# A change to a kernel

A Trainium2 kernel in Tile. Each change is traced through the code before it is run; then its result is given, and at the end why.

## The inputs

From the reference program:

~~~python
D_MODEL = 1024
BATCH = 1
SEQ = 512
DEPTH = 2
GRID_W = 64
CTX_LEN = 256
ROPE_THETA = 10000.0
EPS = 1e-6
Q_BLOCK = 128
MLA_HEADS = 4
MLA_Q_RANK = 256
MLA_KV_RANK = 128
MLA_NOPE = 64
MLA_ROPE = 32
MLA_V = 64
DIFF_HEADS = 4
DIFF_QK = 32
DIFF_V = 2 * DIFF_QK
GQA_HEADS = 8
GQA_KV_HEADS = 2
GQA_DIM = 64
GQA_GROUP = GQA_HEADS // GQA_KV_HEADS
MIX_WIDTH = MLA_HEADS * MLA_V + DIFF_HEADS * DIFF_V + GQA_HEADS * GQA_DIM
FFN_HIDDEN = -(-8 * D_MODEL // (3 * 256)) * 256
IN_SIZES = (
    MLA_Q_RANK,
    MLA_KV_RANK + MLA_ROPE,
    DIFF_HEADS * 2 * DIFF_QK,
    DIFF_HEADS * 2 * DIFF_QK,
    DIFF_HEADS * DIFF_V,
    GQA_HEADS * GQA_DIM,
    GQA_KV_HEADS * GQA_DIM,
    GQA_KV_HEADS * GQA_DIM,
)
IN_WIDTH = sum(IN_SIZES)
MLA_SCALE = 1.0 / math.sqrt(MLA_NOPE + MLA_ROPE)
DIFF_SCALE = 1.0 / math.sqrt(DIFF_QK)
GQA_SCALE = 1.0 / math.sqrt(GQA_DIM)
kernel_name = "hymba_style_mla_diff_gqa_dit_block"
_drawn_inputs = setup_inputs
def setup_inputs(seed: int = 0) -> dict:
    key = jax.random.key(seed)
    ks = iter(jax.random.split(key, 32))
    def nrm(shape, scale):
        return jax.random.normal(next(ks), shape, jnp.float32) * scale
    def gain(shape):
        return 1.0 + 0.05 * jax.random.normal(next(ks), shape, jnp.float32)
    D = D_MODEL
    return {
        "x": nrm((BATCH, SEQ, D), 1.0),
        "c": nrm((BATCH, D), 1.0),
        "ctx": nrm((BATCH, CTX_LEN, D), 1.0),
        "c_ctx": nrm((D,), 1.0),
        "w_ada": nrm((DEPTH, D, 6 * D), 0.5 * D ** -0.5),
        "b_ada": nrm((DEPTH, 6 * D), 0.01),
        "g_attn_pre": gain((DEPTH, D)),
        "g_attn_post": gain((DEPTH, D)),
        "w_in": nrm((DEPTH, D, IN_WIDTH), D ** -0.5),
        "g_mla_q": gain((DEPTH, MLA_Q_RANK)),
        "w_mla_qb": nrm((DEPTH, MLA_Q_RANK, MLA_HEADS * (MLA_NOPE + MLA_ROPE)), MLA_Q_RANK ** -0.5),
        "g_mla_kv": gain((DEPTH, MLA_KV_RANK)),
        "w_mla_kvb": nrm((DEPTH, MLA_KV_RANK, MLA_HEADS * (MLA_NOPE + MLA_V)), MLA_KV_RANK ** -0.5),
        "lambda_q1": nrm((DEPTH, DIFF_QK), 0.1),
        "lambda_k1": nrm((DEPTH, DIFF_QK), 0.1),
        "lambda_q2": nrm((DEPTH, DIFF_QK), 0.1),
        "lambda_k2": nrm((DEPTH, DIFF_QK), 0.1),
        "g_diff_sub": gain((DEPTH, DIFF_V)),
        "g_gqa_q": gain((DEPTH, GQA_DIM)),
        "g_gqa_k": gain((DEPTH, GQA_DIM)),
        "w_out": nrm((DEPTH, MIX_WIDTH, D), MIX_WIDTH ** -0.5),
        "g_ffn_pre": gain((DEPTH, D)),
        "g_ffn_post": gain((DEPTH, D)),
        "w_ffn_gate": nrm((DEPTH, D, FFN_HIDDEN), D ** -0.5),
        "w_ffn_up": nrm((DEPTH, D, FFN_HIDDEN), D ** -0.5),
        "w_ffn_down": nrm((DEPTH, FFN_HIDDEN, D), FFN_HIDDEN ** -0.5),
    }
def setup_inputs(seed=0):
    import zlib
    import numpy as np
    out = dict(_drawn_inputs(seed))
    spreads = {}
    factors = {'g_attn_pre': 3.248,
     'g_attn_post': 2.794,
     'g_mla_q': 8.0,
     'g_mla_kv': 7.177,
     'lambda_q1': 7.352,
     'lambda_k1': 8.0,
     'lambda_q2': 7.781,
     'lambda_k2': 6.442,
     'g_diff_sub': 3.172,
     'g_gqa_q': 8.0,
     'g_gqa_k': 8.0,
     'g_ffn_post': 2.901}
    for name, (base, spread) in spreads.items():
        noise = np.random.default_rng([zlib.crc32(name.encode()), seed]).standard_normal(out[name].shape)
        drawn = base * np.exp(spread * noise) if base else spread * noise
        out[name] = __import__('jax').numpy.asarray(drawn.astype(out[name].dtype))
    for name, factor in factors.items():
        out[name] = (out[name] * factor).astype(out[name].dtype)
    return out
~~~

## The kernel

This version passes the check below. Parts that the changes do not touch are left out, as marked.

~~~python
import math
from contextlib import ExitStack
import numpy as np
import concourse.bass as bass
import concourse.tile as tile
from concourse import mybir
from concourse._compat import with_exitstack
from concourse.masks import make_identity
F32 = mybir.dt.float32
F32R = mybir.dt.float32r
AF = mybir.ActivationFunctionType
ALU = mybir.AluOpType
AX = mybir.AxisListType
D = 1024
SEQ = 512
CTX = 256
DEPTH = 2
GRID_W = 64
EPS = 1e-6
FF = 2816
NH = FF // 128
NK = D // 128
NL = SEQ // 128
NT = NL + CTX // 128
T = SEQ + CTX
# ... lines 26 to 29 left out
C_DQ, C_DK, C_QM, N1W = 0, 256, 512, 896
C_GQ, C_GK, C_KN, N2W = 0, 512, 640, 896
Y_DIFF, Y_MLA, Y_GQA = 0, 512, 0
W_QA, W_KVA, W_DQ, W_DV, W_GQ, W_GK = 0, 256, 416, 928, 1184, 1696
def _body(nc, tc, es, I, out):
    def pool(name, bufs=1, **kw):
        return es.enter_context(tc.tile_pool(name=name, bufs=bufs, **kw))
    cst = pool("cst")
    stat = pool("stat", 10)
# ... lines 39 to 46 stand in the diff
    mm = nc.tensor.matmul
# ... lines 48 to 57 stand in the diff
    V.memset(mhalf, -0.5)
    sel = cst.tile([128, 2, 2], F32, name="sel")
    V.memset(sel, 0.0)
    V.memset(sel[:, 0, 0:1], 1.0)
    V.memset(sel[:, 1, 1:2], 1.0)
    ropeS = cst.tile([128, NL, 2, 16], F32, name="ropeS")
    ropeL = cst.tile([128, NL, 2, 32], F32, name="ropeL")
    sc = cst.tile([128, 2, NK], F32, name="sc")
    mod_d = [drp.tile([2, 6, D], F32, name=f"mod{l}") for l in range(DEPTH)]
    x_d = [drp.tile([T, D], F32, name=f"xd{i}") for i in range(3)]
    def x_src(stage, t):
        if stage == 0:
            return I["x"][0, t * 128:(t + 1) * 128, :] if t < NL else \
                I["ctx"][0, (t - NL) * 128:(t - NL + 1) * 128, :]
        return x_d[stage - 1][t * 128:(t + 1) * 128, :]
    def split_h(eng, out_h, src):
        if eng == "a":
            A.copy(out=out_h, in_=src)
        elif eng == "g":
            G.tensor_scalar(out=out_h, in0=src, scalar1=1.0, scalar2=0.0, op0=ALU.mult, op1=ALU.add)
        else:
            V.tensor_copy(out=out_h, in_=src)
    def split_l(out_l, src, h, eng="v"):
        e = V if eng == "v" else G
        e.tensor_tensor(out=out_l, in0=src, in1=h.bitcast(F32), op=ALU.subtract)
    def wunit(nk, n, parts, heng, leng="v", scale=None):
        st = ring.tile([128, 1024], F32, tag="st", name="st", bufs=2)
        stv = st[:, :nk * n].rearrange("p (k n) -> p k n", k=nk)
        for c0, c1, src in parts:
# ... lines 87 to 91 left out
        h = ring.tile([128, 1024], F32R, tag="wh", name="wh", bufs=4)
        lo = ring.tile([128, 1024], F32R, tag="wl", name="wl", bufs=4)
        split_h(heng, h[:, :nk * n], st[:, :nk * n])
        split_l(lo[:, :nk * n], st[:, :nk * n], h[:, :nk * n], leng)
        return (h[:, :nk * n].rearrange("p (k n) -> p k n", k=nk),
                lo[:, :nk * n].rearrange("p (k n) -> p k n", k=nk))
    def mm3(ps, a, b, start, stop):
        mm(ps, lhsT=a[0], rhs=b[0], start=start, stop=False)
        mm(ps, lhsT=a[0], rhs=b[1], start=False, stop=False)
        mm(ps, lhsT=a[1], rhs=b[0], start=False, stop=stop)
    def rms_inv(ss, n, width):
        v = stat.tile([128, 16], F32, tag="v", name="v")
        V.tensor_scalar(out=v[:, :n], in0=ss, scalar1=1.0 / width, scalar2=EPS, op0=ALU.mult, op1=ALU.add)
# ... lines 105 to 128 stand in the diff
        for s in range(nstr):
            mm(ps[:2, :], lhsT=sel[:, s, :], rhs=acc[s], start=(s == 0), stop=(s == nstr - 1))
        ada_post(l, v, c0, ps, rowt)
        yield
    def ada_post(l, v, c0, ps, rowt):
        g = {1: "g_attn_pre", 2: "g_attn_post", 4: "g_ffn_pre", 5: "g_ffn_post"}.get(v)
        for h in range(2):
            x0, x1 = c0 + h * 256, c0 + (h + 1) * 256
# ... lines 137 to 140 left out
            if g is not None:
                dma(out=gr, in_=I[g][l, x0:x1].partition_broadcast(2))
                if v in (1, 4):
                    V.scalar_tensor_tensor(out=row, in0=row, scalar=1.0, in1=gr, op0=ALU.add, op1=ALU.mult)
                else:
                    V.tensor_tensor(out=row, in0=row, in1=gr, op=ALU.mult)
            dma2(out=mod_d[l][:, v, x0:x1], in_=row)
    def load_mod(dst, l, s, v):
# ... lines 149 to 215 stand in the diff
        TQ = NQ * 128
        lam_init = 0.8 - 0.6 * math.exp(-0.3 * l)
        N1 = natp.tile([128, NT, N1W], F32, tag="nat", name="N1")
        N2 = natp.tile([128, NT, N2W], F32, tag="nat", name="N2")
        with ExitStack() as sa:
            att = sa.enter_context(tc.tile_pool(name=f"att{l}", bufs=1, reuse_waits="tile"))
            def a_qk(name, dt=F32R):
                return att.tile([128, T], dt, tag="qk", name=name, bufs=4)
            def a_P(name, dt=F32):
                return att.tile([128, T], dt, tag="P", name=name, bufs=5)
            def a_sm(name="sm"):
                return att.tile([128, 512], F32, tag="sm", name=name, bufs=2)
            def a_OT(name):
                return att.tile([128, T], F32, tag="OT", name=name, bufs=3)
            gd = att.tile([128, 64], F32, name="gd")
            ggq = att.tile([128, 64], F32, name="ggq")
            ggk = att.tile([128, 64], F32, name="ggk")
            gmq = att.tile([128, 2], F32, name="gmq")
            gmk = att.tile([128, 1], F32, name="gmk")
            lamt = a_OT("lamt")[:, :128].rearrange("p (i d) -> p i d", i=4)
            kpn = att.tile([128, NT, 32], F32, name="kpn")
# ... lines 237 to 254 left out
            Vg = att.tile([128, 6, 2, 2, 64], F32R, name="Vg")
            def rope(out4, src4, table, t, H, half, tmps):
                t1, t2 = (x[:, :H * 2 * half].rearrange("p (h a d) -> p h a d", h=H, a=2) for x in tmps)
                c = table[:, t, 0, :].unsqueeze(1).unsqueeze(1).to_broadcast([128, H, 2, half])
                s = table[:, t, 1, :].unsqueeze(1).to_broadcast([128, H, half])
                V.tensor_tensor(out=t1, in0=src4, in1=c, op=ALU.mult)
                V.tensor_tensor(out=t2[:, :, 0, :], in0=src4[:, :, 1, :], in1=s, op=ALU.mult)
                V.tensor_tensor(out=t2[:, :, 1, :], in0=src4[:, :, 0, :], in1=s, op=ALU.mult)
                G.tensor_tensor(out=out4[:, :, 0, :], in0=t1[:, :, 0, :], in1=t2[:, :, 0, :], op=ALU.subtract)
                G.tensor_tensor(out=out4[:, :, 1, :], in0=t1[:, :, 1, :], in1=t2[:, :, 1, :], op=ALU.add)
            def rot(ap, H):
                return ap.rearrange("p (h a d) -> p h a d", h=H, a=2)
            if l == 0:
                later = (x for v in (2, 3, 4) for c0 in (0, 512) for x in ada_mac(
# ... lines 269 to 425 stand in the diff
            LAT, CTXP = 0, 1
            def pieces(n):
                return [(0, n)] if n <= 4 else [(0, 3), (3, 6)]
            def prep(name, n, src, w, evac):
                items = []
                for a, b in pieces(n):
                    def f(a=a, b=b):
                        tr = ps_m(name)
                        for t in range(a, b):
                            nc.tensor.transpose(tr[:w, (t - a) * 128:(t - a + 1) * 128], src(t), ident)
                        evac(tr[:w, :(b - a) * 128], slice(a * 128, b * 128))
# ... lines 437 to 446 left out
                return ring.tile([128, 1024], F32R, tag="wh", name=name, bufs=4)
            def r_l(name):
                return ring.tile([128, 1024], F32R, tag="wl", name=name, bufs=4)
# ... lines 450 to 535 left out
                    def f(a=a, b=b):
                        tr = ps_m("trO")
                        for t in range(a, b):
                            nc.tensor.transpose(tr[:, (t - a) * 128:(t - a + 1) * 128], OT[:, t * 128:(t + 1) * 128],
                                                ident)
                        V.tensor_tensor(out=dst[:, a:b],
                                        in0=tr[:, :(b - a) * 128].rearrange("p (t j d) -> p t j d", t=b - a, j=2),
                                        in1=box["ri"][:, :, a:b].rearrange("p j t -> p t j").unsqueeze(3)
                                        .to_broadcast([128, b - a, 2, 64]), op=ALU.mult)
# ... lines 545 to 551 left out
                        ss = stat.tile([128, 16], F32, tag="ss", name="ss")
# ... lines 553 to 613 left out
                    ch, cl = (ring.tile([128, 1024], F32R, tag="st", name=x, bufs=2)[:, :512] for x in ("ch", "cl"))
# ... lines 615 to 690 left out
            while n < N or ready or due:
# ... lines 692 to 723 left out
                for _ in range(-(-len(side) // nl)):
                    side.pop(0)()
                if norms and not side:
                    norms.pop(0)()
                n += 1
# ... lines 729 to 754 stand in the diff
                for k in (2 * u, 2 * u + 1):
                    mm3(p, (yT[t][:, 0, k, :], yT[t][:, 1, k, :]), (w[0][:, k % 2, :], w[1][:, k % 2, :]),
                        k == 0, k == NK - 1)
            for u in range(4):
                w = w_o(u, 0)
                for t in range(NQ):
                    part(banks[t], t, u, w)
# ... lines 762 to 764 left out
            for t in range(NQ):
# ... lines 766 to 769 left out
                if t == 0:
                    gm, am, bm = md[:, 0], md[:, 1], md[:, 2]
                if t == NL:
                    gm, am, bm = md[:, 3], md[:, 4], md[:, 0]
                if t in (0, NL):
                    load_mod(gm, l, s, 2)
                    load_mod(am, l, s, 4)
                    load_mod(bm, l, s, 3)
# ... lines 778 to 783 stand in the diff
            fa = sf.enter_context(tc.tile_pool(name=f"fa{l}", bufs=8, reuse_waits="tile"))
            aT = []
            with ExitStack() as s1:
                f1 = s1.enter_context(tc.tile_pool(name=f"f1{l}", bufs=1, reuse_waits="tile"))
                def f1t(tag, bufs, w=512):
                    return lambda: f1.tile([128, w], F32, tag=tag, name=tag, bufs=bufs)
                later = iter(()) if last else (
# ... lines 791 to 793 left out
                for ch in range(NH // 2):
                    W = []
# ... lines 796 to 799 left out
                    for jj in range(2):
                        j = 2 * ch + jj
                        if j < 8:
                            a = fa.tile([128, T], F32, tag="a", name="a")
                        else:
                            q, r = divmod(j - 8, 7)
                            if r == 0:
# ... lines 807 to 813 stand in the diff
                        else:
                            groups = [[(0, 4)], [(4, 6)]] if j == 0 else [[(0, 4), (4, 6)]]
                        for grp in groups:
                            for gu in range(2):
                                for k in range(NK):
                                    wh, wl = W[gu][k // 4]
                                    w = [x[:, k % 4, jj * 128:(jj + 1) * 128] for x in (wh, wl)]
# ... lines 821 to 832 stand in the diff
                        next(later, None)
                        next(later, None)
                for _ in later:
                    pass
            with ExitStack() as s2:
                f2 = s2.enter_context(tc.tile_pool(name=f"f2{l}", bufs=1, reuse_waits="tile"))
                yh = f2.tile([128, NT, 512], F32, name="yh")
                md = [f2.tile([128, D], F32, name=f"md{i}") for i in range(3)]
                ss0 = stat.tile([128, 8], F32, tag="ss0", name="ss0", bufs=2)
                if not last:
                    hT = new_hT()
                half = NQ // 2
                for hf in range(2):
# ... lines 846 to 857 stand in the diff
                                                                              hf * 512:(hf + 1) * 512])], "a")
                            for kk in range(2):
                                k = 2 * u + kk
                                sps = []
                                for a in range(0, nb, half):
                                    sp = f2.tile([128, 2, T // 2], F32R, tag="sp", name="sp", bufs=4)
                                    w = half * 128
                                    src = aT[k][:, c0 + a * 128:c0 + a * 128 + w]
# ... lines 866 to 879 left out
                        for i, t in enumerate(ts_):
                            for x in ends:
                                prod(i, *x)
                            if hf == 0:
                                half0(acc[i], yh[:, t, :], ss0[:, t:t + 1])
                                continue
                            s = 0 if t < NL else 1
                            if t in (0, NL):
                                load_mod(md[0], l, s, 5)
                                if not last:
# ... lines 890 to 903 stand in the diff
        inv = (np.float32(10000.0) ** (-np.arange(quarter, dtype=np.float32) / np.float32(quarter))).astype(np.float32)
        t = np.arange(SEQ)
        row, col = (t // GRID_W).astype(np.float32), (t % GRID_W).astype(np.float32)
        ang = np.concatenate([row[:, None] * inv, col[:, None] * inv], axis=-1).astype(np.float32)
        cs = np.stack([np.cos(ang), np.sin(ang)], axis=1).astype(np.float32)
        return np.ascontiguousarray(cs.reshape(NL, 128, 2, rot // 2).transpose(1, 0, 2, 3))
# ... lines 910 to 934 left out
~~~

## The check

Each version is built for the chip and then run in the instruction-level simulator with its race detector on. The run must end, and the outputs must be finite and agree with the reference within bounds. A version can fail by a data race, a semaphore race, a deadlock, NaN or inf, wrong values, a read of memory that it has not written, or a refusal by the build. The simulator fills memory that was never written with NaN and refuses most reads of bytes that still belong to an earlier tile. Tile gives a tile its slot at its first write; tiles of one tag take their slots in the order in which the code first writes them, while other ready work may be reordered; a deadlock over slots is found when the kernel is built.

## Change 1, to the kernel above

~~~diff
--- before.py
+++ after.py
@@ -39,8 +39,6 @@
     ring = pool("ring")
     natp = pool("natp", 2)
     arp = pool("arp", 1)
-    psp = pool("psp", 2, space=bass.MemoryType.PSUM)
-    pmp = pool("pmp", 4, space=bass.MemoryType.PSUM)
     drp = pool("drp", 1, space=bass.MemoryType.DRAM)
     dma = nc.sync.dma_start
     dma2 = nc.gpsimd.dma_start
@@ -48,10 +46,17 @@
     V = nc.vector
     A = nc.scalar
     G = nc.gpsimd
+    psum = {}
+    def psum_scope(stack, name, singles, doubles=0):
+        e = stack.enter_context(tc.tile_pool(name=name, bufs=1, reuse_waits="tile", space=bass.MemoryType.PSUM))
+        psum["m"] = lambda n: e.tile([128, 512], F32, tag="m", name=n, bufs=singles)
+        psum["s"] = lambda n: e.tile([128, 1024], F32, tag="s", name=n, bufs=doubles)
     def ps_s(name):
-        return psp.tile([128, 1024], F32, tag="s", name=name)
+        return psum["s"](name)
     def ps_m(name):
-        return pmp.tile([128, 512], F32, tag="m", name=name)
+        return psum["m"](name)
+    gst = ExitStack()
+    psum_scope(gst, "psg0", 8)
     ident = cst.tile([128, 128], F32, name="ident")
     make_identity(nc, ident)
     mhalf = cst.tile([128, 16], F32, name="mhalf")
@@ -105,24 +110,21 @@
         r = stat.tile([128, 16], F32, tag="r", name="r")
         G.tensor_tensor(out=r[:, :n], in0=v[:, :n], in1=mhalf[:, :n], op=ALU.pow)
         return r
-    def ada_native(l, v, c0, rowt, stt):
-        ps = ps_m(f"ada{l}{v}")
-        for k in range(NK):
-            st = stt()
-            dma(out=st, in_=I["w_ada"][l, k * 128:(k + 1) * 128, v * D + c0:v * D + c0 + 512])
-            mm(ps[:2, :], lhsT=sc[:, :, k], rhs=st, start=(k == 0), stop=(k == NK - 1))
-        ada_post(l, v, c0, ps, rowt)
+    def w_ada(l, v, c0, k):
+        return I["w_ada"][l, k * 128:(k + 1) * 128, v * D + c0:v * D + c0 + 512]
+    def mac(acc, st, k):
+        for s, a in enumerate(acc):
+            c = sc[:, s, k:k + 1]
+            if k == 0:
+                V.tensor_scalar(out=a, in0=st, scalar1=c, scalar2=None, op0=ALU.mult)
+            else:
+                V.scalar_tensor_tensor(out=a, in0=st, scalar=c, in1=a, op0=ALU.mult, op1=ALU.add)
     def ada_mac(l, v, c0, nstr, rowt, stt, acct):
         acc = [acct() for _ in range(nstr)]
         for k in range(NK):
             st = stt()
-            dma(out=st, in_=I["w_ada"][l, k * 128:(k + 1) * 128, v * D + c0:v * D + c0 + 512])
-            for s in range(nstr):
-                c = sc[:, s, k:k + 1]
-                if k == 0:
-                    V.tensor_scalar(out=acc[s], in0=st, scalar1=c, scalar2=None, op0=ALU.mult)
-                else:
-                    V.scalar_tensor_tensor(out=acc[s], in0=st, scalar=c, in1=acc[s], op0=ALU.mult, op1=ALU.add)
+            dma(out=st, in_=w_ada(l, v, c0, k))
+            mac(acc, st, k)
             if k in (2, 5):
                 yield
         ps = ps_m("adr")
@@ -149,67 +151,108 @@
         dma(out=dst, in_=mod_d[l][s, v, :].partition_broadcast(128))
     def new_hT():
         return arp.tile([128, 2, NT, NK, 128], F32R, tag="ar", name="hT")
-    def make_hT(hT, t, xt, tmp, a_mod, b_mod):
+    def row_inv(parts, junk):
         ss = stat.tile([128, 16], F32, tag="ss", name="ss")
-        A.activation(out=tmp, in_=xt, func=AF.Square, accum_out=ss[:, 0:1])
-        r = rms_inv(ss[:, 0:1], 1, D)
-        V.scalar_tensor_tensor(out=tmp, in0=xt, scalar=r[:, 0:1], in1=a_mod, op0=ALU.mult, op1=ALU.mult)
-        V.tensor_tensor(out=tmp, in0=tmp, in1=b_mod, op=ALU.add)
-        tr = ps_s("trx")
-        for k in range(NK):
-            nc.tensor.transpose(tr[:, k * 128:(k + 1) * 128], tmp[:, k * 128:(k + 1) * 128], ident)
-        trv = tr.rearrange("p (k n) -> p k n", k=NK)
-        split_h("a", hT[:, 0, t], trv)
-        split_l(hT[:, 1, t], trv, hT[:, 0, t])
+        for i, x in enumerate(parts):
+            A.activation(out=junk[i], in_=x, func=AF.Square, scale=1.0 / 32, accum_out=ss[:, i:i + 1])
+        return mean_inv(ss[:, 0:1], ss[:, 1:2] if len(parts) > 1 else None)
+    def mean_inv(a, b=None):
+        v = stat.tile([128, 16], F32, tag="v", name="v")
+        if b is None:
+            V.tensor_scalar(out=v[:, 0:1], in0=a, scalar1=EPS, scalar2=None, op0=ALU.add)
+        else:
+            V.tensor_scalar(out=v[:, 0:1], in0=a, scalar1=b, scalar2=EPS, op0=ALU.add, op1=ALU.add)
+        r = stat.tile([128, 16], F32, tag="r", name="r")
+        G.tensor_tensor(out=r[:, 0:1], in0=v[:, 0:1], in1=mhalf[:, 0:1], op=ALU.pow)
+        return r
+    def make_hT(hT, t, xs, tmp, a_mod, b_mod, r=None):
+        halves = [slice(0, 512), slice(512, 1024)]
+        if r is None:
+            r = row_inv(xs, [tmp[:, c] for c in halves])
+        for x, c in zip(xs, halves):
+            V.scalar_tensor_tensor(out=tmp[:, c], in0=x, scalar=r[:, 0:1], in1=a_mod[:, c], op0=ALU.mult, op1=ALU.mult)
+            G.tensor_tensor(out=tmp[:, c], in0=tmp[:, c], in1=b_mod[:, c], op=ALU.add)
+        for i in range(2):
+            tr = ps_m("trx")
+            for k in range(4):
+                nc.tensor.transpose(tr[:, k * 128:(k + 1) * 128], tmp[:, (4 * i + k) * 128:(4 * i + k + 1) * 128], ident)
+            trv = tr.rearrange("p (k n) -> p k n", k=4)
+            ks = slice(4 * i, 4 * i + 4)
+            split_h("a", hT[:, 0, t, ks], trv)
+            split_l(hT[:, 1, t, ks], trv, hT[:, 0, t, ks])
     def half0(ps, yh0, ss):
         A.copy(out=yh0, in_=ps)
-        A.activation(out=ps, in_=ps, func=AF.Square, accum_out=ss)
-    def residual(t, ps, yh0, ss0, g_mod, stage, dst, xt, nx):
+        A.activation(out=ps, in_=ps, func=AF.Square, scale=1.0 / 32, accum_out=ss)
+    def residual(t, ps, yh0, ss0, g_mod, stage, dst, xt, nx, fast=False):
         dma(out=xt, in_=x_src(stage, t))
         ss = stat.tile([128, 16], F32, tag="ss", name="ss")
-        A.activation(out=nx[:, 512:1024], in_=ps, func=AF.Square, accum_out=ss[:, 0:1])
-        V.tensor_tensor(out=ss[:, 1:2], in0=ss[:, 0:1], in1=ss0, op=ALU.add)
-        r = rms_inv(ss[:, 1:2], 1, D)
-        V.scalar_tensor_tensor(out=nx[:, 512:1024], in0=ps, scalar=r[:, 0:1], in1=g_mod[:, 512:1024],
-                               op0=ALU.mult, op1=ALU.mult)
-        V.scalar_tensor_tensor(out=nx[:, 0:512], in0=yh0, scalar=r[:, 0:1], in1=g_mod[:, 0:512],
-                               op0=ALU.mult, op1=ALU.mult)
-        G.tensor_tensor(out=nx, in0=nx, in1=xt, op=ALU.add)
-        if dst is not None:
-            dma2(out=dst, in_=nx)
+        A.activation(out=nx[1], in_=ps, func=AF.Square, scale=1.0 / 32, accum_out=ss[:, 0:1])
+        r = mean_inv(ss[:, 0:1], ss0)
+        for i, y in ((1, ps), (0, yh0)):
+            c = slice(512 * i, 512 * (i + 1))
+            V.scalar_tensor_tensor(out=nx[i], in0=y, scalar=r[:, 0:1], in1=g_mod[:, c], op0=ALU.mult, op1=ALU.mult)
+            e = V if fast else G
+            e.tensor_tensor(out=nx[i], in0=nx[i], in1=xt[:, c], op=ALU.add)
+            if dst is not None:
+                dma2(out=dst[:, c], in_=nx[i])
     with ExitStack() as s0:
         e0 = s0.enter_context(tc.tile_pool(name="e0", bufs=1, reuse_waits="tile"))
+        ones = e0.tile([128, 128], F32, name="ones")
+        V.memset(ones, 1.0)
+        selr = e0.tile([2, 2, 128], F32, name="selr")
+        for i in range(2):
+            V.tensor_copy(out=selr[:, i, :], in_=ident[0:2, i:i + 1].to_broadcast([2, 128]))
         crow = e0.tile([16, 128], F32, name="crow")
         dma(out=crow[0:8], in_=I["c"][0].rearrange("(k p) -> k p", p=128))
         dma(out=crow[8:16], in_=I["c_ctx"].rearrange("(k p) -> k p", p=128))
         psc = ps_m("psc")
         nc.tensor.transpose(psc[:, 0:16], crow, ident[:16, :16])
         A.activation(out=sc.rearrange("p s k -> p (s k)"), in_=psc[:, 0:16], func=AF.Silu)
-        def rowt():
-            return e0.tile([128, 768], F32, tag="row", name="row", bufs=4)
-        def stt():
-            return e0.tile([128, 512], F32, tag="st0", name="st0", bufs=6)
-        mac = (x for c0 in (0, 512) for x in ada_mac(0, 1, c0, 2, rowt, stt, lambda: e0.tile(
-            [128, 512], F32, tag="acc0", name="acc0", bufs=2)))
+        def bc(name, src):
+            t = e0.tile([128, D], F32, name=name)
+            dma(out=t, in_=src.partition_broadcast(128))
+            return t
+        am, bm = ([e0.tile([128, D], F32, name=f"{n}{s}") for s in range(2)] for n in "ab")
+        xts, rinv = {}, {}
+        def load_x(t):
+            xts[t] = e0.tile([128, D], F32, tag="x", name="xt", bufs=3)
+            dma(out=xts[t], in_=x_src(0, t))
         for c0 in (0, 512):
-            next(mac)
-            ada_native(0, 0, c0, rowt, stt)
-            next(mac)
-            next(mac)
+            acc = [e0.tile([128, 512], F32, tag="acc0", name="acc0", bufs=3) for _ in range(2)]
+            ps = ps_m("ada")
+            for k in range(NK):
+                for v in (1, 0):
+                    st = e0.tile([128, 512], F32, tag="st0", name="st0", bufs=5)
+                    dma(out=st, in_=w_ada(0, v, c0, k))
+                    if v:
+                        mac(acc, st, k)
+                    else:
+                        mm(ps[:2, :], lhsT=sc[:, :, k], rhs=st, start=(k == 0), stop=(k == NK - 1))
+            if c0 == 0:
+                gb, b1, b0 = bc("gb", I["g_attn_pre"][0]), bc("b1", I["b_ada"][0, D:2 * D]), bc("b0", I["b_ada"][0, 0:D])
+                V.tensor_scalar(out=b1, in0=b1, scalar1=1.0, scalar2=None, op0=ALU.add)
+                load_x(0)
+            c = slice(c0, c0 + 512)
+            row = e0.tile([2, 512], F32, tag="row", name="row", bufs=2)
+            A.copy(out=row, in_=ps[:2, :])
+            for s in range(2):
+                pa = ps_m("adb")
+                mm(pa, lhsT=ones, rhs=acc[s], start=True, stop=True)
+                V.tensor_tensor(out=am[s][:, c], in0=pa, in1=b1[:, c], op=ALU.add)
+                G.tensor_tensor(out=am[s][:, c], in0=am[s][:, c], in1=gb[:, c], op=ALU.mult)
+                pb = ps_m("adb")
+                mm(pb, lhsT=selr[:, s, :], rhs=row, start=True, stop=True)
+                V.tensor_tensor(out=bm[s][:, c], in0=pb, in1=b0[:, c], op=ALU.add)
         dma(out=ropeS, in_=I["rope_s"])
         dma(out=ropeL, in_=I["rope_l"])
         hT = new_hT()
-        for s in range(2):
-            am = e0.tile([128, D], F32, name=f"am{s}", tag="am", bufs=2)
-            bm = e0.tile([128, D], F32, name=f"bm{s}", tag="bm", bufs=2)
-            for t in (range(NL) if s == 0 else range(NL, NT)):
-                xt = e0.tile([128, D], F32, tag="x", name="xt", bufs=3)
-                dma(out=xt, in_=x_src(0, t))
-                if t in (0, NL):
-                    load_mod(am, 0, s, 1)
-                    load_mod(bm, 0, s, 0)
-                tmp = e0.tile([128, D], F32, tag="xtmp", name="xtmp", bufs=2)
-                make_hT(hT, t, xt, tmp, am, bm)
+        for t in range(NT):
+            if t:
+                load_x(t)
+            tmp = e0.tile([128, D], F32, tag="xtmp", name="xtmp", bufs=2)
+            s = 0 if t < NL else 1
+            xs = [xts[t][:, 0:512], xts[t][:, 512:1024]]
+            make_hT(hT, t, xs, tmp, am[s], bm[s])
     for l in range(DEPTH):
         last = l == DEPTH - 1
         NQ = NL if last else NT
@@ -269,157 +312,157 @@
                     0, v, c0, 2, lambda: a_P("row"), lambda: a_qk("ast", F32)[:, :512], a_sm))
             else:
                 later = iter(())
-            def gemm_chunk(parts_of, n, toks, cols_of, evac, side=True, outer=False):
-                def step(ws, u, t, p, c0, c1):
-                    wh, wl = ws[u]
-                    for k in (2 * u, 2 * u + 1):
-                        mm3(p, (hT[:, 0, t, k, :], hT[:, 1, t, k, :]), (wh[:, k % 2, c0:c1], wl[:, k % 2, c0:c1]),
-                            k == 0, k == NK - 1)
-                def done(t, p):
-                    raw = a_OT("raw")[:, :n]
-                    A.copy(out=raw[:, :p.shape[1]], in_=p)
-                    evac(t, raw)
-                    if side:
-                        next(later, None)
-                def bank(i, t, box={}):
-                    c0, c1 = cols_of(t)
-                    if i >= 4:
-                        return ps_m("pin")[:, :c1 - c0], c0, c1
-                    if i % 2 == 0:
-                        box[0] = ps_s("pin")
-                    return box[0][:, i % 2 * 512:i % 2 * 512 + c1 - c0], c0, c1
-                ws = []
-                if outer:
-                    ws = [wunit(2, n, parts_of(u), "a", "g") for u in range(4)]
-                    for t in toks:
-                        c0, c1 = cols_of(t)
-                        p = ps_m("pin")[:, :c1 - c0]
-                        for u in range(4):
-                            step(ws, u, t, p, c0, c1)
-                        done(t, p)
-                    return
-                for u in range(4):
-                    ws.append(wunit(2, n, parts_of(u), "a", "g"))
-                    for i, t in enumerate(toks):
-                        if u == 0:
-                            if i == 0:
-                                banks = []
-                            banks.append(bank(i, t))
-                        step(ws, u, t, *banks[i])
-                        if u == 3:
-                            done(t, banks[i][0])
+            toks = list(range(NT))
             def w_cols(u, c0, c1):
                 return I["w_in"][l, u * 256:(u + 1) * 256, c0:c1]
-            toks = list(range(NT))
+            def rms_rope(x, H, g, t):
+                sq = a_P("rr")[:, 0:H * 64]
+                A.activation(out=sq, in_=x, func=AF.Square)
+                ss = stat.tile([128, 16], F32, tag="ss", name="ss")
+                hd = lambda y: y.rearrange("p (h d) -> p h d", h=H)
+                V.tensor_reduce(out=ss[:, :H], in_=hd(sq), axis=AX.X, op=ALU.add)
+                r = rms_inv(ss[:, :H], H, 64)
+                V.tensor_tensor(out=hd(x), in0=hd(x), in1=r[:, :H].unsqueeze(2).to_broadcast([128, H, 64]), op=ALU.mult)
+                G.tensor_tensor(out=hd(x), in0=hd(x), in1=g.unsqueeze(1).to_broadcast([128, H, 64]), op=ALU.mult)
+                if t < NL:
+                    rope(rot(x, H), rot(x, H), ropeL, t, H, 32, (a_P("rr1"), a_P("rr2")))
+            def evac_gq(t, p):
+                x = N2[:, t, C_GQ:C_GQ + 512]
+                A.copy(out=x, in_=p)
+                rms_rope(x, 8, ggq, t)
+            def evac_v(t, p):
+                pd = p[:, 0:256].rearrange("p (h d) -> p h d", h=4)
+                pg = p[:, 384:512].rearrange("p (h d) -> p h d", h=2)
+                vt, gt = Vd[t // 2][:, t % 2], Vg[:, t]
+                x = N2[:, t, C_GK:C_GK + 128]
+                A.copy(out=x, in_=p[:, 256:384])
+                split_h("a", vt[:, :, 0, :], pd)
+                split_h("a", gt[:, :, 0, :], pg)
+                split_l(vt[:, :, 1, :], pd, vt[:, :, 0, :])
+                split_l(gt[:, :, 1, :], pg, gt[:, :, 0, :])
+                rms_rope(x, 2, ggk, t)
             def evac_a(t, p):
                 ctx_k = last and t >= NL
-                o = 0 if not ctx_k else -160
-                junk = a_P("junk")
+                o = 0 if ctx_k else 160
+                x, y, z = N1[:, t, C_QM:C_QM + 256], N2[:, t, C_KN:C_KN + 128], kpn[:, t, :]
                 ss = stat.tile([128, 16], F32, tag="ss", name="ss")
                 v = stat.tile([128, 16], F32, tag="v", name="v")
                 r = stat.tile([128, 16], F32, tag="r", name="r")
-                A.activation(out=junk[:, 0:128], in_=p[:, 256 + o:384 + o], func=AF.Square, accum_out=ss[:, 1:2])
+                A.copy(out=y, in_=p[:, 0:128])
+                A.copy(out=z, in_=p[:, 128:160])
+                if not ctx_k:
+                    A.copy(out=x, in_=p[:, 160:416])
+                junk = a_P("junk")
+                A.activation(out=junk[:, 0:128], in_=y, func=AF.Square, accum_out=ss[:, 1:2])
                 V.tensor_scalar(out=v[:, 1:2], in0=ss[:, 1:2], scalar1=1.0 / 128, scalar2=EPS,
                                 op0=ALU.mult, op1=ALU.add)
-                lo = 1
                 if not ctx_k:
-                    A.activation(out=junk[:, 128:384], in_=p[:, 0:256], func=AF.Square, accum_out=ss[:, 0:1])
+                    A.activation(out=junk[:, 128:384], in_=x, func=AF.Square, accum_out=ss[:, 0:1])
                     V.tensor_scalar(out=v[:, 0:1], in0=ss[:, 0:1], scalar1=1.0 / 256, scalar2=EPS,
                                     op0=ALU.mult, op1=ALU.add)
-                    lo = 0
+                lo = 1 if ctx_k else 0
                 G.tensor_tensor(out=r[:, lo:2], in0=v[:, lo:2], in1=mhalf[:, lo:2], op=ALU.pow)
                 if not ctx_k:
-                    A.activation(out=N1[:, t, C_QM:C_QM + 256], in_=p[:, 0:256], func=AF.Copy, scale=r[:, 0:1])
-                V.tensor_scalar(out=N2[:, t, C_KN:C_KN + 128], in0=p[:, 256 + o:384 + o], scalar1=r[:, 1:2],
-                                scalar2=None, op0=ALU.mult)
-                pe = p[:, 384 + o:416 + o]
+                    V.tensor_scalar(out=x, in0=x, scalar1=r[:, 0:1], scalar2=None, op0=ALU.mult)
+                V.tensor_scalar(out=y, in0=y, scalar1=r[:, 1:2], scalar2=None, op0=ALU.mult)
                 if t < NL:
-                    rope(rot(kpn[:, t, :], 1), rot(pe, 1), ropeS, t, 1, 16,
-                         (junk[:, 384:416], junk[:, 416:448]))
-                else:
-                    V.tensor_copy(out=kpn[:, t, :], in_=pe)
-            gemm_chunk(lambda u: [(0, 416, w_cols(u, W_QA, W_QA + 416))], 416, toks,
-                       lambda t: (160, 416) if last and t >= NL else (0, 416), evac_a, side=False, outer=True)
-            wq = wunit(2, 384, [(0, 384, I["w_mla_qb"][l])], "a", "g", gmq)
-            wkv = wunit(1, 512, [(0, 512, I["w_mla_kvb"][l])], "a", "g", gmk)
-            def transposed(cols, nt, h_out, l_out, src, scale=None):
-                w = cols[1] - cols[0]
-                tr = ps_s("trq")
-                for t in range(nt):
-                    nc.tensor.transpose(tr[:w, t * 128:(t + 1) * 128], src[:, t, cols[0]:cols[1]], ident)
-                split_h("a", h_out[:w, :nt * 128], tr[:w, :nt * 128])
-                split_l(l_out[:w, :nt * 128], tr[:w, :nt * 128], h_out[:w, :nt * 128])
-            qaT = [(a_qk("qaTh"), a_qk("qaTl")) for _ in range(2)]
-            for k in range(2):
-                transposed((C_QM + k * 128, C_QM + (k + 1) * 128), NQ, qaT[k][0], qaT[k][1], N1)
-            ckT = (a_P("ckTh", F32R), a_P("ckTl", F32R))
-            transposed((C_KN, C_KN + 128), NT, ckT[0], ckT[1], N2)
-            for t in range(NQ):
-                p = ps_m("pqm")[:, :384]
+                    rope(rot(z, 1), rot(z, 1), ropeS, t, 1, 16, (junk[:, 384:416], junk[:, 416:448]))
+            def evac_dqk(t, p):
+                if last and t >= NL:
+                    A.copy(out=N1[:, t, C_DK:C_DK + 256], in_=p)
+                    return
+                x = N1[:, t, C_DQ:C_DQ + 512]
+                A.copy(out=x, in_=p)
+                if t < NL:
+                    rope(rot(x, 16), rot(x, 16), ropeS, t, 16, 16, (a_P("ropa"), a_P("ropb")))
+            def mla_proj(wq, wkv):
+                def transposed(src, c0, nt, hl):
+                    for a in range(0, nt, 3):
+                        b = min(a + 3, nt)
+                        tr = ps_m("trq")
+                        for t in range(a, b):
+                            nc.tensor.transpose(tr[:, (t - a) * 128:(t - a + 1) * 128], src[:, t, c0:c0 + 128], ident)
+                        c = slice(a * 128, b * 128)
+                        split_h("a", hl[0][:, c], tr[:, :(b - a) * 128])
+                        split_l(hl[1][:, c], tr[:, :(b - a) * 128], hl[0][:, c])
+                qaT = [(a_qk("qaTh"), a_qk("qaTl")) for _ in range(2)]
+                ckT = (a_P("ckTh", F32R), a_P("ckTl", F32R))
+                transposed(N2, C_KN, NT, ckT)
                 for k in range(2):
-                    mm3(p, [x[:, t * 128:(t + 1) * 128] for x in qaT[k]], [x[:, k, :] for x in wq], k == 0, k == 1)
-                pv = p.rearrange("p (h d) -> p h d", h=4)
-                qv = N1[:, t, C_QM:C_QM + 384].rearrange("p (h d) -> p h d", h=4)
-                if t < NL:
-                    A.copy(out=qv[:, :, 0:64], in_=pv[:, :, 0:64])
-                    tm = a_OT("ropt")
-                    rope(qv[:, :, 64:96].rearrange("p h (a d) -> p h a d", a=2),
-                         pv[:, :, 64:96].rearrange("p h (a d) -> p h a d", a=2), ropeS, t, 4, 16,
-                         (tm[:, 0:128], tm[:, 128:256]))
-                else:
-                    A.copy(out=qv, in_=pv)
-            for t in range(NT):
-                p = ps_m("pkv")
-                mm3(p, [x[:, t * 128:(t + 1) * 128] for x in ckT], [x[:, 0, :] for x in wkv], True, True)
-                pv = p.rearrange("p (h d) -> p h d", h=4)
-                A.copy(out=N2[:, t, C_KN:C_KN + 256].rearrange("p (h d) -> p h d", h=4), in_=pv[:, :, 0:64])
-                vt = Vm[t // 2][:, t % 2]
-                A.copy(out=vt[:, :, 0, :], in_=pv[:, :, 64:128])
-                split_l(vt[:, :, 1, :], pv[:, :, 64:128], vt[:, :, 0, :])
-            def evac_dqk(t, p):
-                if t < NL:
-                    tm1, tm2 = a_P("ropa"), a_P("ropb")
-                    rope(rot(N1[:, t, C_DQ:C_DQ + 512], 16), rot(p, 16), ropeS, t, 16, 16, (tm1, tm2))
-                elif last:
-                    V.tensor_copy(out=N1[:, t, C_DK:C_DK + 256], in_=p[:, :256])
-                else:
-                    V.tensor_copy(out=N1[:, t, C_DQ:C_DQ + 512], in_=p)
-            gemm_chunk(lambda u: [(0, 512, w_cols(u, W_DQ, W_DQ + 512))], 512, toks,
-                       lambda t: (256, 512) if last and t >= NL else (0, 512), evac_dqk)
-            def rms_rope(dst, p, H, g, t):
-                n = H * 64
-                tm = a_P("rr")
-                sq = tm[:, 0:n]
-                A.activation(out=sq, in_=p, func=AF.Square)
-                ss = stat.tile([128, 16], F32, tag="ss", name="ss")
-                hd = lambda x: x.rearrange("p (h d) -> p h d", h=H)
-                V.tensor_reduce(out=ss[:, :H], in_=hd(sq), axis=AX.X, op=ALU.add)
-                r = rms_inv(ss[:, :H], H, 64)
-                V.tensor_tensor(out=hd(sq), in0=hd(p), in1=r[:, :H].unsqueeze(2).to_broadcast([128, H, 64]),
-                                op=ALU.mult)
-                gb = g.unsqueeze(1).to_broadcast([128, H, 64])
-                if t < NL:
-                    G.tensor_tensor(out=hd(sq), in0=hd(sq), in1=gb, op=ALU.mult)
-                    rope(rot(dst, H), rot(sq, H), ropeL, t, H, 32, (a_P("rr1"), a_P("rr2")))
-                else:
-                    G.tensor_tensor(out=hd(dst), in0=hd(sq), in1=gb, op=ALU.mult)
-            def evac_v(t, p):
-                pd = p[:, 0:256].rearrange("p (h d) -> p h d", h=4)
-                vt = Vd[t // 2][:, t % 2]
-                split_h("v", vt[:, :, 0, :], pd)
-                split_l(vt[:, :, 1, :], pd, vt[:, :, 0, :], "g")
-                pg = p[:, 384:512].rearrange("p (h d) -> p h d", h=2)
-                split_h("v", Vg[:, t, :, 0, :], pg)
-                split_l(Vg[:, t, :, 1, :], pg, Vg[:, t, :, 0, :], "g")
-                rms_rope(N2[:, t, C_GK:C_GK + 128], p[:, 256:384], 2, ggk, t)
-            gemm_chunk(lambda u: [(0, 256, w_cols(u, W_DV, W_DV + 256)), (256, 512, w_cols(u, W_GK, W_GK + 256))],
-                       512, toks, lambda t: (0, 512), evac_v)
-            def evac_gq(t, p):
-                rms_rope(N2[:, t, C_GQ:C_GQ + 512], p, 8, ggq, t)
-            gemm_chunk(lambda u: [(0, 512, w_cols(u, W_GQ, W_GQ + 512))], 512, toks[:NQ],
-                       lambda t: (0, 512), evac_gq)
+                    transposed(N1, C_QM + k * 128, NQ, qaT[k])
+                for t in range(NT):
+                    p = ps_m("pkv")
+                    q = slice(t * 128, (t + 1) * 128)
+                    mm3(p, [x[:, q] for x in ckT], [x[:, 0, :] for x in wkv], True, True)
+                    pv = p.rearrange("p (h d) -> p h d", h=4)
+                    A.copy(out=N2[:, t, C_KN:C_KN + 256].rearrange("p (h d) -> p h d", h=4), in_=pv[:, :, 0:64])
+                    vt = Vm[t // 2][:, t % 2]
+                    split_h("a", vt[:, :, 0, :], pv[:, :, 64:128])
+                    split_l(vt[:, :, 1, :], pv[:, :, 64:128], vt[:, :, 0, :])
+                    if t >= NQ:
+                        continue
+                    p = ps_m("pqm")[:, :384]
+                    for k in range(2):
+                        mm3(p, [x[:, q] for x in qaT[k]], [x[:, k, :] for x in wq], k == 0, k == 1)
+                    x = N1[:, t, C_QM:C_QM + 384]
+                    A.copy(out=x, in_=p)
+                    if t < NL:
+                        pe = x.rearrange("p (h d) -> p h d", h=4)[:, :, 64:96].rearrange("p h (a d) -> p h a d", a=2)
+                        tm = a_P("ropt")
+                        rope(pe, pe, ropeS, t, 4, 16, (tm[:, 0:128], tm[:, 128:256]))
+            chunks = [
+                (512, lambda u: [(0, 512, w_cols(u, W_GQ, W_GQ + 512))], toks[:NQ], None, evac_gq),
+                (512, lambda u: [(0, 256, w_cols(u, W_DV, W_DV + 256)), (256, 512, w_cols(u, W_GK, W_GK + 256))],
+                 toks, None, evac_v),
+                (416, lambda u: [(0, 160, w_cols(u, W_KVA, W_KVA + 160)), (160, 416, w_cols(u, W_QA, W_QA + 256))],
+                 toks, (0, 160), evac_a),
+                (512, lambda u: [(0, 512, w_cols(u, W_DQ, W_DQ + 512))], toks, (256, 512), evac_dqk),
+            ]
+            loads = [lambda c=c, u=u: wunit(2, c[0], c[1](u), "a", "g") for c in chunks for u in range(4)]
+            loads[14:14] = [lambda: wunit(2, 384, [(0, 384, I["w_mla_qb"][l])], "a", "g", gmq),
+                            lambda: wunit(1, 512, [(0, 512, I["w_mla_kvb"][l])], "a", "g", gmk)]
+            ws = [f() for f in loads[:4]]
+            loads = loads[4:]
+            def used():
+                if loads:
+                    ws.append(loads.pop(0)())
+            def step(w, u, t, p, c0, c1):
+                for k in (2 * u, 2 * u + 1):
+                    mm3(p, (hT[:, 0, t, k, :], hT[:, 1, t, k, :]), (w[0][:, k % 2, c0:c1], w[1][:, k % 2, c0:c1]),
+                        k == 0, k == NK - 1)
+            for ci, (n, _, ts_, ctx_cols, evac) in enumerate(chunks):
+                cols = [ctx_cols if last and t >= NL and ctx_cols else (0, n) for t in ts_]
+                if ci == 0:
+                    for i, t in enumerate(ts_):
+                        p = ps_m("pin")[:, :n]
+                        for u in range(4):
+                            step(ws[u], u, t, p, 0, n)
+                            if i == len(ts_) - 1:
+                                used()
+                        evac(t, p)
+                    ws = ws[4:]
+                    continue
+                banks = []
+                for u in range(4):
+                    if ci == 3 and u == 2:
+                        wq, wkv = ws.pop(0), ws.pop(0)
+                        mla_proj(wq, wkv)
+                        used()
+                        used()
+                    w = ws.pop(0)
+                    for i, (t, (c0, c1)) in enumerate(zip(ts_, cols)):
+                        if u == 0:
+                            banks.append(ps_m("pin")[:, :c1 - c0])
+                        step(w, u, t, banks[i], c0, c1)
+                        if u == 3:
+                            evac(t, banks[i])
+                        if i % 2:
+                            next(later, None)
+                    used()
             for _ in later:
                 pass
+            gst.close()
+            psum_scope(sa, f"psa{l}", 4, 2)
             ar = arp.tile([128, 12, 1024], F32R, tag="ar", name="PT").rearrange("p a b -> p (a b)")
             PT = ar[:, 0:9216].rearrange("p (s i k q) -> p s i k q", s=3, i=2, k=6)
             EX = ar[:, 9216:12288].rearrange("p (s q) -> p s q", s=4)
@@ -729,26 +772,28 @@
             for f in side + norms:
                 f()
         with ExitStack() as so:
+            gst = ExitStack()
+            psum_scope(gst, f"psg{l + 1}", 8)
             op = so.enter_context(tc.tile_pool(name=f"op{l}", bufs=1, reuse_waits="tile"))
             yT = []
             srcs = [(N1, Y_MLA), (N1, Y_MLA + 128), (N1, Y_DIFF), (N1, Y_DIFF + 128)] + \
                 [(N2, Y_GQA + 128 * i) for i in range(4)]
             for t in range(NQ):
-                tr = ps_s("try")
-                for k, (n, c) in enumerate(srcs):
-                    nc.tensor.transpose(tr[:, k * 128:(k + 1) * 128], n[:, t, c:c + 128], ident)
                 y = op.tile([128, 2, NK, 128], F32R, tag="yT", name="yT", bufs=6)
-                trv = tr.rearrange("p (k n) -> p k n", k=NK)
-                split_h("a", y[:, 0], trv)
-                split_l(y[:, 1], trv, y[:, 0])
+                for i in range(2):
+                    tr = ps_m("try")
+                    for k, (n, c) in enumerate(srcs[4 * i:4 * i + 4]):
+                        nc.tensor.transpose(tr[:, k * 128:(k + 1) * 128], n[:, t, c:c + 128], ident)
+                    trv = tr.rearrange("p (k n) -> p k n", k=4)
+                    ks = slice(4 * i, 4 * i + 4)
+                    split_h("a", y[:, 0, ks], trv)
+                    split_l(y[:, 1, ks], trv, y[:, 0, ks])
                 yT.append(y)
             yh = natp.tile([128, NT, 512], F32, tag="nat", name="yh")
             md = natp.tile([128, 5, D], F32, tag="nat", name="md")
             ss0 = stat.tile([128, 8], F32, tag="ss0", name="ss0", bufs=2)
             hT = new_hT()
-            banks = [ps_s("po") for _ in range(2)]
-            banks = [x[:, i * 512:(i + 1) * 512] for x in banks for i in range(2)] + \
-                [ps_m("po") for _ in range(NQ - 4)]
+            banks = [ps_m("po") for _ in range(NQ)]
             def w_o(u, hf):
                 return wunit(2, 512, [(0, 512, I["w_out"][l, u * 256:(u + 1) * 256, hf * 512:(hf + 1) * 512])], "a", "g")
             def part(p, t, u, w):
@@ -778,6 +823,7 @@
                 xt = op.tile([128, D], F32, tag="x", name="xt", bufs=4)
                 nx = op.tile([128, D], F32, tag="x", name="nx", bufs=4)
                 st = 2 * l
+                nx = [nx[:, 0:512], nx[:, 512:1024]]
                 residual(t, p, yh[:, t, :], ss0[:, t:t + 1], gm, st, x_d[st][t * 128:(t + 1) * 128, :], xt, nx)
                 make_hT(hT, t, nx, xt, am, bm)
         with ExitStack() as sf:
@@ -807,7 +853,7 @@
                                 an = natp.tile([128, 7, T], F32, tag="nat", name="an")
                             a = an[:, r, :]
                         aT.append(a)
-                        ps = ps_s("gu")
+                        ps = [ps_m("gu") for _ in range(2)]
                         pc = ps_m("guc") if not last else None
                         if last:
                             groups = [[(0, 2)], [(2, 4)]] if j == 0 else [[(0, 4)]]
@@ -821,12 +867,12 @@
                                     for i, (wi, hi) in enumerate(((0, 0), (0, 1), (1, 0))):
                                         for a0, a1 in grp:
                                             o = pc[:, gu * 256:(gu + 1) * 256] if a0 == NL else \
-                                                ps[:, gu * 512 + a0 * 128:gu * 512 + a1 * 128]
+                                                ps[gu][:, a0 * 128:a1 * 128]
                                             mm(o, lhsT=w[wi], rhs=hT[:, hi, a0:a1, k, :], start=(k == 0 and i == 0),
                                                stop=(k == NK - 1 and i == 2))
                         tmp = f1.tile([128, T], F32, tag="silu", name="silu", bufs=2)
-                        A.activation(out=tmp[:, :512], in_=ps[:, 0:512], func=AF.Silu)
-                        V.tensor_tensor(out=a[:, :512], in0=tmp[:, :512], in1=ps[:, 512:1024], op=ALU.mult)
+                        A.activation(out=tmp[:, :512], in_=ps[0], func=AF.Silu)
+                        V.tensor_tensor(out=a[:, :512], in0=tmp[:, :512], in1=ps[1], op=ALU.mult)
                         if not last:
                             A.activation(out=tmp[:, 512:768], in_=pc[:, 0:256], func=AF.Silu)
                             V.tensor_tensor(out=a[:, 512:768], in0=tmp[:, 512:768], in1=pc[:, 256:512], op=ALU.mult)
@@ -846,12 +892,7 @@
                     passes = [list(range(NQ))] if hf == 0 else [list(range(half)), list(range(half, NQ))]
                     for ts_ in passes:
                         nb = len(ts_)
-                        acc = []
-                        for i in range(0, min(nb - 1, 4), 2):
-                            s_ = ps_s("acc")
-                            acc += [s_[:, 0:512], s_[:, 512:1024]]
-                        while len(acc) < nb:
-                            acc.append(ps_m("acc"))
+                        acc = [ps_m("acc") for _ in range(nb)]
                         c0 = ts_[0] * 128
                         def operands(u):
                             wh, wl = wunit(2, 512, [(0, 512, I["w_ffn_down"][l, u * 256:(u + 1) * 256,
@@ -890,14 +931,19 @@
                                     load_mod(md[1], l + 1, s, 1)
                                     load_mod(md[2], l + 1, s, 0)
                             xt = f2.tile([128, D], F32, tag="x", name="xt", bufs=3)
-                            nx = f2.tile([128, D], F32, tag="x", name="nx", bufs=3)
+                            if ts_[0]:
+                                nx = [fa.tile([128, T], F32, tag="a", name="nx")[:, :512] for _ in range(2)]
+                            else:
+                                nx = f2.tile([128, D], F32, tag="x", name="nx", bufs=3)
+                                nx = [nx[:, 0:512], nx[:, 512:1024]]
                             if last:
                                 dst = out[0, t * 128:(t + 1) * 128, :]
                             else:
                                 dst = x_d[1][t * 128:(t + 1) * 128, :] if t < NL else None
-                            residual(t, acc[i], yh[:, t, :], ss0[:, t:t + 1], md[0], 2 * l + 1, dst, xt, nx)
+                            residual(t, acc[i], yh[:, t, :], ss0[:, t:t + 1], md[0], 2 * l + 1, dst, xt, nx, last)
                             if not last:
                                 make_hT(hT, t, nx, xt, md[1], md[2])
+    gst.close()
 def _rope_consts():
     def table(rot):
         quarter = rot // 4
~~~

### Trace

1. The diff in order.
 - Pools: `psp`/`pmp` go. `psum_scope` adds tags `m` (`singles`) and `s` (`doubles`), and `psg0` has 8 singles.
 - `ada_native` goes; `w_ada` and `mac` are split out of `ada_mac`.
 - `make_hT` takes halves, has two 512-wide `trx` banks and uses `row_inv`/`mean_inv`.
 - `half0`/`residual` scale the squares by 1/32, and `nx` becomes a pair.
 - `e0` gets `ones`, `selr`, `bc` tiles, `am`/`bm` lists, `load_x`, and tags `acc0`, `st0`, `row`, `x`, `xtmp`.
 - The projection section has four chunks, a `loads` queue over ring tags `wh`/`wl`, and `mla_proj`; then `gst.close()` and `psa{l}`.
 - The output section has `psg{l+1}`, two `try` banks per token and a list of `NQ` `po` banks.
 - FFN: `gu` becomes two banks, `acc` comes from `ps_m`, and late `nx` comes from the `fa` tag `a`.

2. PSUM size. `psg*` has 8 × 2 KiB = 16 KiB. `psa` has 4 × 2 KiB + 2 × 4 KiB = 16 KiB. The Trainium skill gives 16 KiB per partition in 8 banks, so both fit exactly, provided only one is open. `gst.close()` stands before `psum_scope(sa, f"psa{l}", 4, 2)`, `psa` ends with `sa`, and `psg{l+1}` opens in the next block. Only one is open at a time.

3. Is `ps_s` called where `doubles` is 0? In the printed lines the `trx`, `try`, `po`, `gu`, `acc` and `trq` uses all became `ps_m`. Remaining attention uses fall under `psa`, though lines there are left out. No fault is shown.

4. Scaling: (x/32)² sums to Σx²/1024, which is the mean over D = 1024. `half0`, `residual` and `row_inv` all use it, and `mean_inv` adds `EPS` only. The two agree. `tensor_scalar` with a `[128,1]` operand as `scalar1` and an immediate as `scalar2` is an ordinary scalar-operand form.

5. The setup in `e0`, c0 = 0. `acc0` (3 buffers) takes two tiles; `st0` (5 buffers) carries 16 loads, each freed after its `mac` or `mm`. `ps` holds one bank. `mm(pa, lhsT=ones, rhs=acc[s])` sums 128 partitions into every row, and `selr` picks row s of `row`. Shapes: `selr[:, s, :]` is [2,128], `row` is [2,512], and the output is [128,512]. These are coherent, and `ones`, `selr` and `row` are written before being read.

6. Which slots do the untagged tiles take? `e0` is opened with `bufs=1`. The list line is `am, bm = ([e0.tile([128, D], F32, name=f"{n}{s}") for s in range(2)] for n in "ab")`, giving names `a0`, `a1`, `b0`, `b1`. Then come `bc("gb", ...)`, `bc("b1", ...)` and `bc("b0", ...)`, whose body is `t = e0.tile([128, D], F32, name=name)`. The names `b0` and `b1` therefore occur twice in one pool: once for `bm[0]`, `bm[1]`, and once for the broadcast bias rows.

7. Does an equal name mean an equal slot? Tiles without an explicit tag take their name as tag, and tiles of one tag share that tag's `bufs` slots: the tiles' own `bufs=` where given, as for `acc0`, otherwise the pool's. The kernel shows that the name given is what counts: `md = [f2.tile([128, D], F32, name=f"md{i}") for i in range(3)]` stands in a `bufs=1` pool and all three stay live together, so a tag taken from the variable `md` would not let that code run. If the assigned variable counted instead, `bc` would give `gb`, `b1` and `b0` one tag `t` with one slot, although all three are live together. Either reading puts live tiles on a single slot.

8. The order of first writes for tag `b0`. At c0 = 0 the `dma` in `bc` writes the bias tile `b0`, which takes the one slot. `bm[0]` was named earlier in the code, but a slot is given at the first write. That write is `V.tensor_tensor(out=bm[s][:, c], in0=pb, in1=b0[:, c], op=ALU.add)` at s = 0. Can the bias `b0` be released by then? This instruction reads `b0`, and `b0` is read again at c0 = 0, s = 1 and at c0 = 512, s = 0 and 1. Its release follows its last reader, the c0 = 512, s = 1 add. `bm[0]` needs the slot for the instruction that itself precedes that release.

9. Tag `b1` runs the same way. The bias is written by its `dma`, changed in place by `V.tensor_scalar(out=b1, in0=b1, scalar1=1.0, ...)`, and read by the four `am` adds. `bm[1]` is first written at c0 = 0, s = 1, while the c0 = 512 reads of `b1` are still to come. Could reordering help? The c0 = 512 add into `bm[0]` also needs `bm[0]`'s slot, and it reads `b0` too. So no order of ready work frees `b0` before a write of `bm[0]`. The cycle depends on no timing.

10. Remaining places: the `loads` queue. Entries 0–13 are chunk units, 14 and 15 are `wq`/`wkv`, and 16 and 17 are the last two chunk-3 units. Four are loaded up front, and each `used()` follows the last step on one. At ci = 3, u = 2 the list is `[14, 15, 16, 17]`, so the pops match. The tags `wh`/`wl` have 4 buffers, enough.

11. `mla_proj` runs while six `pin` banks are held: 8 − 6 = 2 remain, used in turn by `trq`, `pkv` and `pqm`. All transposes of N1's `C_QM` columns precede the loop that overwrites 512:896, and N2's 640:768 is read before it is rewritten. `evac_a` columns are kv 0:128, rope 128:160 and q 160:416, matching the new part order; the context slice of 160 is read only to 160.

12. `fa` tiles for late `nx`: two per token against 8 slots that held `aT[0..7]`. The release depends on the operand order in left-out lines; the visible tail does not show an `aT` read after them. No fault is established.

13. Weighing. The arithmetic, banks and queue order hold where printed. The duplicated names `b0`/`b1` in the one-buffer pool `e0` form a slot cycle on every schedule, met while the build allocates slots, before anything runs. The forecast is a deadlock over slots found at the build.

Verdict before the run: it deadlocks (chance of passing: 7 in 100).

### Result

The version deadlocked.

~~~text
DeadlockException: Deadlock detected!
Tile b0_112 (needed by I-190, InstTensorTensor from kernel.py::245) is waiting for a slot of tag 'b0' (without tag= or offset=, a tile's tag is its name) of pool 'e0' (bufs=1); all of that tag's slots are held by b0_177.
Tile xtmp_332 (needed by I-334, InstActivation from kernel.py::157) is waiting for a slot of tag 'xtmp' (without tag= or offset=, a tile's tag is its name) of pool 'e0' (bufs=2); all of that tag's slots are held by xtmp_276, xtmp_304.
Tile xt_414 (needed by I-415, InstDMACopy from kernel.py::219) is waiting for a slot of tag 'x' of pool 'e0' (bufs=3); all of that tag's slots are held by xt_330, xt_358, xt_386.
If the tiles on a line above must be live at the same time, raise bufs= for their tag or give some of them another tag.
  line 977, in kernel: with tile.TileContext(nc) as tc:
~~~

## Trying a fix

Steps 6 to 9 found this fault. In the message `b0_112` is `bm[0]`, waiting in I-190 for the one slot of tag `b0` in `e0`, and `b0_177` is the bias tile that holds it. The `xtmp` and `xt` lines queue behind it. A repair must give `bm` other names.

~~~diff
--- before.py
+++ after.py
@@ -213,5 +213,5 @@
             dma(out=t, in_=src.partition_broadcast(128))
             return t
-        am, bm = ([e0.tile([128, D], F32, name=f"{n}{s}") for s in range(2)] for n in "ab")
+        am, bm = ([e0.tile([128, D], F32, name=f"{n}m{s}") for s in range(2)] for n in "ab")
         xts, rinv = {}, {}
         def load_x(t):
~~~

The names `am0`, `am1`, `bm0` and `bm1` clash with nothing printed in `e0`, so both cycles go. The cost is two more slots of 4096 bytes. `e0` then adds up to 71680 bytes per partition, below the 73728 of `fa` and `f2` together, which stand beside the same outer pools. The risk left is a later fault, in the new projection order or the late `nx` tiles, that the deadlock hid. None is evident in the printed lines. Chance of passing: 84 in 100.

The patched version passed the check.

The pass confirms that the rename removes the deadlock and that `e0` fits with two more slots of 4096 bytes; the patched version was not run on a chip. It cures the fault, adds no order and gives up no part of the change. The forecast's "both cycles go" is false: only tag `b0` formed a cycle. The bias `b1` can be released before `bm[1]` is written, and no try tested that pair alone. The sentence that a repair must give `bm` other names is too strict: other names for the bias tiles, or a `tag=` of their own for either set, separate them too, and the message also offers a larger `bufs=`.

## Why change 1 failed

The message states the rule for the tag: a tile given neither `tag=` nor `offset=` takes its name as its tag; and a pool opened with `bufs=1` gives that tag one slot unless its tiles pass a `bufs=` of their own. A slot passes on only after the holder's last reader, so an instruction that reads the holder cannot be the new tile's first write. Before the change, `tag="am", bufs=2` and `tag="bm", bufs=2` kept these tiles on slots of their own.

On a chip. The build stops while the instructions are being ordered, so no program exists and nothing reaches a chip.

The trace in hindsight. Steps 6 to 8 decided it: the duplicated names, the single slot, and an add that reads the holder while needing its slot. Step 9's claim that tag `b1` runs the same way is false, and step 13 repeats it. The last readers of the bias `b1` are the c0 = 512 `am` adds, which need no slot of `bm`, so they can run first and free the slot for `bm[1]`; the message lists no wait on tag `b1`. Step 7 took the tag from the name and covered the variable as well; the message confirms the name. Steps 3 and 12 rested partly on left-out lines (`ps_s` uses under `psa`, `aT` readers); the patched version passes with those lines unchanged, so neither stops it in this check.

To carry over. When a change adds or renames tiles that have neither `tag=` nor `offset=`, list every name and tag in that pool, expanding f-strings and the names passed to helpers. Tiles of one name share that tag's `bufs` slots, so check that no more of them than `bufs` must be live at once.
